# A change to a kernel

A Trainium2 kernel in raw Bass. Each change is traced through the code before it is run; then its result is given, and at the end why.

## The inputs

From the reference program:

~~~python
D_MODEL = 1024
BATCH = 1
SEQ = 4096
DEPTH = 1
CHUNK = 64
HEAD_DIM = 64
A_Q_HEADS = 8
A_KV_HEADS = 2
A_GROUP = A_Q_HEADS // A_KV_HEADS
A_WINDOW = 128
A_BACK_CHUNKS = A_WINDOW // CHUNK - 1
A_WIDTH = A_Q_HEADS * HEAD_DIM
A_KV_WIDTH = A_KV_HEADS * HEAD_DIM
B_HEADS = 8
B_BACK_CHUNKS = 8
B_MAX_REL = 128
B_WIDTH = B_HEADS * HEAD_DIM
N_BRANCHES = 2
ROT_DIM = HEAD_DIM // 4
ROPE_THETA = 500000.0
EPS = 1e-5
NEG_INF = -1e30
IN_SPLITS = [A_WIDTH, A_KV_WIDTH, A_KV_WIDTH, A_WIDTH,
             B_WIDTH, B_WIDTH, B_WIDTH, B_WIDTH,
             D_MODEL, D_MODEL]
IN_TOTAL = int(sum(IN_SPLITS))
kernel_name = "hybrid_swa_sink_chunked_relpos_block"
_drawn_inputs = setup_inputs
def setup_inputs(seed: int = 0) -> dict:
    key = jax.random.key(seed)
    ks = jax.random.split(key, 12)
    f32 = jnp.float32
    x = jax.random.normal(ks[0], (BATCH, SEQ, D_MODEL), f32)
    norm_g = 1.0 + 0.02 * jax.random.normal(ks[1], (DEPTH, D_MODEL), f32)
    w_in = jax.random.normal(ks[2], (DEPTH, D_MODEL, IN_TOTAL), f32) * D_MODEL ** -0.5
    a_sinks = 0.5 * jax.random.normal(ks[3], (DEPTH, A_Q_HEADS), f32)
    b_rel_bias = 0.1 * jax.random.normal(ks[4], (DEPTH, B_HEADS, 2 * B_MAX_REL + 1), f32)
    w_br_a = jax.random.normal(ks[5], (DEPTH, A_WIDTH, D_MODEL), f32) * A_WIDTH ** -0.5
    w_br_b = jax.random.normal(ks[6], (DEPTH, B_WIDTH, D_MODEL), f32) * B_WIDTH ** -0.5
    gate_bias = 0.02 * jax.random.normal(ks[7], (DEPTH, N_BRANCHES, D_MODEL), f32)
    w_out = jax.random.normal(ks[8], (DEPTH, D_MODEL, D_MODEL), f32) * D_MODEL ** -0.5
    final_g = 1.0 + 0.02 * jax.random.normal(ks[9], (D_MODEL,), f32)
    return {"x": x, "norm_g": norm_g, "w_in": w_in, "a_sinks": a_sinks,
            "b_rel_bias": b_rel_bias, "w_br_a": w_br_a, "w_br_b": w_br_b,
            "gate_bias": gate_bias, "w_out": w_out, "final_g": final_g}
def setup_inputs(seed=0):
    import zlib
    import numpy as np
    out = dict(_drawn_inputs(seed))
    spreads = {}
    factors = {'norm_g': 8.0, 'a_sinks': 8.0, 'b_rel_bias': 8.0, 'gate_bias': 8.0, 'final_g': 2.85}
    for name, (base, spread) in spreads.items():
        noise = np.random.default_rng([zlib.crc32(name.encode()), seed]).standard_normal(out[name].shape)
        drawn = base * np.exp(spread * noise) if base else spread * noise
        out[name] = __import__('jax').numpy.asarray(drawn.astype(out[name].dtype))
    for name, factor in factors.items():
        out[name] = (out[name] * factor).astype(out[name].dtype)
    return out
~~~

## The kernel

This version passes the check below. Parts that the changes do not touch are left out, as marked.

~~~python
import concourse.bass as bass
from concourse import mybir
import numpy as np
FP32 = mybir.dt.float32
FP32R = mybir.dt.float32r
BF16 = mybir.dt.bfloat16
ALU = mybir.AluOpType
ACT = mybir.ActivationFunctionType
AX = mybir.AxisListType
P = 128
D = 1024
KT = D // P
SEQ = 4096
BLK = 512
TT = BLK // P
NBLK = SEQ // BLK
HD = 64
PAIRS = 4
SETS = 2 * PAIRS
CHUNK = 64
A_KEYS = 2 * P
B_KEYS = 5 * P
B_HALF = B_KEYS // 2
BACK = B_KEYS // P - 1
NEG = -1e30
EPS = 1e-5
SCALE = HD ** -0.5
A_TILES = [0, 1, 2, 3, -1]
B_TILES = [-1, 0, -2, 1, -3, 2, -4, 3]
def key_tiles(head):
    return A_TILES if head < SETS else B_TILES
def queries_of(head, j):
    back = 1 if head < SETS else BACK
    t0, t1 = max(j, 0), min(TT - 1, j + back)
    return t0, t1 - t0 + 1
def weight_tiles():
    tiles = [("k", 0), ("v", 0)]
    for s in range(SETS):
        if s >= PAIRS:
            tiles += [("v", s), ("k", s)]
        tiles += [("q", s), ("z", s)]
    for d in range(KT):
        tiles += [("ga", d), ("gb", d), ("br", d)]
    return tiles + [("o", e) for e in range(KT)]
TILES = weight_tiles()
NW = len(TILES)
assert NW % 2 == 0
QUARTERS = 4
def block_plan():
    plan = []
    def tile(name, n):
        i = TILES.index((name, n))
        return [[("mm", i, c)] for c in range(QUARTERS - 1)] + [[("mm", i, QUARTERS - 1), ("job", name, n)]]
    def projections(s):
        if s == SETS:
            return tile("ga", 0) + tile("gb", 0)
        if s < PAIRS:
            q, z = tile("q", s), tile("z", s)
            return [*q, *z[:3], [*z[3], ("rope", s)]]
        k, v, q, z = (tile(n, s) for n in "kvqz")
        return [*v, *k[:2], [("turn_v", s), *k[2]], k[3], *q, *z]
    lead = [*tile("k", 0), *tile("v", 0), [("rope_k", 0)], *tile("q", 0), [("turn_v", 0)],
            *tile("z", 0), [("rope", 0)]]
    for t in range(TT):
        lead[2 * t + 1] = [*lead[2 * t + 1], ("square", t)]
        lead[2 * t + 4] = [*lead[2 * t + 4], ("finish", t)]
    for steps in lead:
        plan += steps
    plan += [("scores", 0, t) for t in range(TT)]
    slots = [(head, i) for head in range(2 * SETS) for i in range(len(key_tiles(head)))]
    due = {slot: [] for slot in slots}
    for s in range(1, SETS + 1):
        first, end = (0 if s == 1 else slots.index((2 * s - 3, 0)) + 3), (
            slots.index((2 * s - 1, 0)) if s < SETS else len(slots))
        fill = projections(s)
        for n, steps in enumerate(fill):
            due[slots[first + n * (end - first) // len(fill)]] += steps
    for head, i in slots:
        plan.append(("turn_p", head, i))
        if head + 1 < 2 * SETS and i < TT:
            plan.append(("scores", head + 1, i))
        plan += due[(head, i)]
        if i:
            plan.append(("values", head, i - 1))
        elif head:
            plan.append(("values", head - 1, len(key_tiles(head - 1)) - 1))
            if head % 2 == 0:
                plan.append(("gate", head // 2 - 1))
        if head % 2 and i == 0:
            plan.append(("denominators", head // 2))
        if head % 2 and i == 2:
            plan.append(("norm", head // 2))
    plan += [("values", 2 * SETS - 1, len(B_TILES) - 1), ("gate", SETS - 1)]
    for d in range(KT):
        if d:
            for steps in tile("ga", d) + tile("gb", d):
                plan += steps
        i = TILES.index(("br", d))
        plan += [("mm", i, 0), ("mm", i, 1), ("job", "ya", d), ("mm", i, 2), ("mm", i, 3), ("job", "yb", d)]
    plan.append(("fetch_rows",))
    for e in range(KT):
        if 1 <= e <= TT:
            plan.append(("next_norm", e - 1))
        for steps in tile("o", e):
            plan += steps
        if e:
            plan.append(("turn_o", e - 1))
        if 2 <= e <= TT + 1:
            plan += [("next_turn", e - 2, 0), ("next_turn", e - 2, 1)]
    plan.append(("turn_o", KT - 1))
    return plan
PLAN = block_plan()
def check_plan():
    order, inside, open_ = [], 0, None
    for step in PLAN:
        if step[0] == "mm":
            if step[2] == 0:
                order.append(step[1])
                inside = 0
            open_ = step[1] if step[2] < QUARTERS - 1 else None
        elif step[0] in USES_ACC and step[0] != "job" and open_ is not None:
            inside += 1
            assert inside < 2, step
    assert order == list(range(NW))
FIRST_X = 2 * TT
USES_ACC = ("job", "turn_v", "rope_k", "rope", "norm", "turn_o", "next_turn")
check_plan()
def numbered(steps, kinds):
    return {step: n for n, step in enumerate(s for s in steps if s[0] in kinds)}
JOB = numbered(PLAN, USES_ACC)
JOB_LAST = numbered([s for s in PLAN if s[0] != "next_turn"], USES_ACC)
NJOB = len(JOB)
assert NJOB % 2 == 0
TURN = {s[1:]: n for s, n in numbered(PLAN, ("turn_p",)).items()}
ROPE_NO = numbered(PLAN, ("rope_k", "rope"))
NTURN = len(TURN)
assert NTURN % 2 == 0
NUNIT = 2 * SETS * TT
NROPE = PAIRS + 1
NHIST = 2 + 2 * PAIRS
def program(nc, x, w, near, far, sinks, norm_g, final_g, gate_b, rope_tab, perm, eye, out):
    off = [(nc.sbuf_base + 63) // 64 * 64]
    def at(name, shape, dt, offset):
        return nc.alloc_sbuf_tensor_at(name, shape, dt, offset=offset)
    def sb(name, shape, dt=FP32):
        size = int(np.prod(shape[1:])) * (2 if dt == BF16 else 4)
        here = off[0]
        off[0] += (size + 63) // 64 * 64
        return at(name, shape, dt, here)
# ... lines 150 to 156 left out
    k_a = sb("k_a", [P, P + BLK])
# ... lines 158 to 169 left out
    probs = [at(f"probs{i}", [P, TT, B_KEYS], FP32, m_at + 4 * TT * B_KEYS * i) for i in range(2)]
# ... lines 171 to 173 left out
    pre_hi = at("pre_hi", [P, BLK], FP32R, pt_at + 12 * BLK)
    pre_lo = at("pre_lo", [P, BLK], FP32R, pt_at + 16 * BLK)
    pre_rot = at("pre_rot", [P, BLK], FP32, pt_at + 20 * BLK)
    assert pt_at + 24 * BLK <= off[0]
    bias = sb("bias", [P, 9, A_KEYS])
    g_in = sb("g_in", [P, D])
    g_out = sb("g_out", [P, D])
    cs = sb("cs", [P, 2, BLK])
    turned = [sb(f"turned{i}", [P, BLK]) for i in range(2)]
    th = sb("th", [P, 2, BLK])
    gate = sb("gate", [P, BLK])
    part = sb("part", [P, BLK])
    whole = sb("whole", [P, BLK])
    ident = sb("ident", [P, P])
    perm_raw = sb("perm_raw", [P, P])
    perm_r = sb("perm_r", [P, P], FP32R)
    far_sb = sb("far_sb", [P, 8])
    sink_sb = sb("sink_sb", [P, 8])
    gb_raw = sb("gb_raw", [P, 2 * KT])
    gb_half = sb("gb_half", [P, 2 * KT])
    sums = sb("sums", [P, 2, 2 * TT])
    negm = sb("negm", [P, 2, 2 * TT])
    mx = sb("mx", [P, 2])
# ... lines 197 to 204 left out
    acc = [nc.alloc_psum_tensor(f"acc{i}", [P, BLK], FP32) for i in range(2)]
    sc = [nc.alloc_psum_tensor(f"sc{i}", [P, 2, BLK], FP32) for i in range(2)]
    ps_pt = nc.alloc_psum_tensor("ps_pt", [P, BLK], FP32)
    ps_o = nc.alloc_psum_tensor("ps_o", [P, BLK], FP32)
# ... lines 209 to 213 left out
    acc_full = sem("acc_full")
    acc_free = [sem(f"acc_free{i}") for i in range(2)]
    scores_full = sem("scores_full")
    scores_shaped = sem("scores_shaped")
    max_ready = sem("max_ready")
    neg_ready = sem("neg_ready")
    probs_ready = sem("probs_ready")
# ... lines 221 to 256 left out
    N_CONSTS = 8
    def number(b, step):
        return (JOB_LAST if isinstance(b, int) and b == NBLK - 1 else JOB)[step]
    def job(b, step):
        return b * NJOB + (FIRST_X + number(b, step))
    def wait_full(eng, b, step):
        eng.wait_ge(acc_full, job(b, step) + 1)
    def freed(b, step):
        k = number(b, step)
        return acc_free[k % 2], b * (NJOB // 2) + ((FIRST_X + k) // 2 + 1)
    def wait_freed(eng, b, step):
        eng.wait_ge(*freed(b, step))
    def bank(b, step):
        return acc[number(b, step) % 2]
    def free(b, step):
        return acc_free[number(b, step) % 2]
    def unit(b, head, t):
        return b * NUNIT + (head * TT + t)
    def last_job(n):
        return ("job", "yb" if TILES[n][0] == "br" else TILES[n][0], TILES[n][1])
    def wait_tile_loaded(eng, b, n):
        eng.wait_ge(w_in[n % 2], 16 * (b * (NW // 2) + (n // 2 + 1)))
    def wait_tile_used(eng, b, n):
        if n < 0:
            b, n = b - 1, n + NW
        eng.wait_ge(acc_full, job(b, last_job(n)) + 1)
    def turn_wait(eng, b, k):
        if k < 0:
            b, k = b - 1, k + NTURN
        eng.wait_ge(pt_out[k % 2], b * (NTURN // 2) + (k // 2 + 1))
    def blocks(eng, body):
        body(0, True, False)
        with eng.Fori(1, NBLK - 1) as b:
            body(b, False, False)
        body(NBLK - 1, False, True)
    blk = nc.Block()
    with blk as block:
        @block.sync
        def _(sp):
            def load_w(b, n):
                if n >= NW:
                    b, n = b + 1, n - NW
                g = b * NW + n
                if not (isinstance(b, int) and g < 2):
                    sp.wait_ge(w_split, g - 1)
                sp.dma_start(w_raw[n % 2][:, :], w[n]).then_inc(w_in[n % 2], 16)
            def load_x(b, t):
                sp.dma_start(x_in[t % 2][:, :], x[bass.ds(b * BLK + t * P, P), :]).then_inc(x_came[t % 2], 16)
            def store(b, t):
                sp.wait_ge(o_done, b * TT + (t + 1))
                sp.dma_start(out[bass.ds(b * BLK + t * P, P), :], rows[:, t, :]).then_inc(out_sent, 16)
# ... lines 308 to 311 left out
            for dst, src in ((ident[:, :], eye), (perm_raw[:, :], perm), (g_in[:, :], norm_g),
                             (g_out[:, :], final_g), (bias[:, 0:8, :], near), (far_sb[:, :], far),
                             (sink_sb[:, :], sinks), (gb_raw[:, :], gate_b)):
                sp.dma_start(dst, src).then_inc(consts_in, 16)
            sp.dma_start(cs[:, :, :], rope_tab[0]).then_inc(cs_in, 16)
            for t in range(2, TT):
                sp.wait_ge(acc_full, 2 * (t - 1))
                load_x(0, t)
            def body(b, first, last):
                for step in PLAN:
                    if step[0] == "mm" and step[2] == 0 and not (last and step[1] + 2 >= NW):
# ... lines 323 to 326 left out
                    elif step[0] == "fetch_rows":
                        wait_full(sp, b, ("job", "yb", KT - 1))
                        sp.dma_start(rows[:, :, :],
                                     x[bass.ds(b * BLK, BLK), :].rearrange("(t p) d -> p t d", p=P)).then_inc(rows_in, 16)
# ... lines 331 to 343 left out
        def _(pool):
            def hold(semaphore, count):
                pool.wait_ge(semaphore, count)
                pool.sem_inc(pool_waited, 1)
            pool.memset(mhalf[:, :], -0.5).then_inc(zeroed, 1)
            pool.memset(k_a[:, 0:P], 0.0).then_inc(zeroed, 1)
            pool.memset(v_a[:, 0, :], 0.0).then_inc(zeroed, 1)
            pool.memset(k_b[:, :, 0:BLK], 0.0).then_inc(zeroed, 1)
            pool.memset(v_b[:, 0:TT, :], 0.0).then_inc(zeroed, 1)
            pool.wait_ge(zeroed, 5)
            def rsqrt(which, t, count, got, mid, done):
                hold(got, count)
                pool.tensor_scalar(var[:, which, t:t + 1], ssq[:, which, t:t + 1], 1.0 / D, EPS,
                                   ALU.mult, ALU.add).then_inc(mid, 1)
                hold(mid, count)
                pool.tensor_tensor(rstd[:, which, t:t + 1], var[:, which, t:t + 1], mhalf[:, :],
                                   ALU.pow).then_inc(done, 1)
            for t in range(TT):
                rsqrt(0, t, t + 1, x_ssq, x_var, x_rstd)
            def body(b, first, last):
                for step in PLAN:
                    if step[0] == "values" and not last:
# ... lines 366 to 370 left out
                        if s == PAIRS - 1:
                            pool.tensor_copy(k_a[:, 0:P], k_a[:, BLK:BLK + P]).then_inc(hist, 1)
                        else:
                            pool.tensor_copy(k_b[:, s - PAIRS, 0:BLK], k_b[:, s - PAIRS, BLK:2 * BLK]).then_inc(hist, 1)
# ... lines 375 to 386 left out
            blocks(pool, body)
            for t in range(TT):
                rsqrt(1, t, (NBLK - 1) * TT + (t + 1), o_ssq, o_var, o_rstd)
        @block.tensor
        def _(pe):
            pe.wait_ge(consts_ready, 1)
            def claim(b, step):
                k = number(b, step)
                pe.wait_ge(acc_free[k % 2], b * (NJOB // 2) + (FIRST_X + k) // 2)
            def wait_both(b, early, late):
                wait_freed(pe, b, late)
                if number(b, early) % 2 != number(b, late) % 2:
                    wait_freed(pe, b, early)
            def claim_with(b, step, source):
                claim(b, step)
                if number(b, source) % 2 != number(b, step) % 2:
                    wait_freed(pe, b, source)
            def turn_x(dst, t, half):
                for c in range(4):
                    k = 4 * half + c
                    mm = pe.transpose(dst[:, c * P:(c + 1) * P],
                                      x_in[t % 2][:, k * P:(k + 1) * P], ident[:, :])
                mm.then_inc(acc_full, 1)
            for t in range(TT):
                pe.wait_ge(x_normed, t + 1)
# ... lines 412 to 416 left out
            def products(b, first, n, c):
# ... lines 418 to 422 left out
                if c == 0:
                    pe.wait_ge(w_split, b * NW + (n + 1))
                if n == 0 and c == 0:
                    pe.wait_ge(acc_free[1], b * (NJOB // 2) + FIRST_X // 2)
                if branch and idx == 0 and c % 2 == 0:
                    pe.wait_ge(y_done, b * SETS + (PAIRS, SETS)[c // 2])
                if name == "o" and idx == 0:
                    pe.wait_ge(m_done, b * KT + 2 * (c + 1))
                src_hi, src_lo = (y_hi, y_lo) if branch else (m_hi, m_lo) if name == "o" else (h_hi, h_lo)
                dst = bank(b, target)
                for k in (2 * c, 2 * c + 1):
                    hi = w_hi[n % 2][:, k * P:(k + 1) * P]
                    lo = w_lo[n % 2][:, k * P:(k + 1) * P]
                    begin = k == 0 or branch and k == 4
                    end = k == KT - 1 or branch and k == 3
                    pe.matmul(dst[:, :], hi, src_hi[:, k, :], start=begin, stop=False)
                    pe.matmul(dst[:, :], hi, src_lo[:, k, :], start=False, stop=False)
                    mm = pe.matmul(dst[:, :], lo, src_hi[:, k, :], start=False, stop=end)
                if end:
                    mm.then_inc(acc_full, 1)
            def scores(b, first, head, t):
                s, hh = head // 2, head % 2
                g = head * TT + t
                if not (first and g < 2):
                    pe.wait_ge(probs_ready, b * NUNIT + (g - 1))
                a_branch = s < PAIRS
                if t == 0 and hh == 0:
                    if a_branch:
                        pe.wait_ge(rope_done, b * NROPE + (s + 2))
                        if not first:
                            pe.wait_ge(hist, (b - 1) * NHIST + 1)
                    else:
                        wait_both(b, ("job", "k", s), ("job", "q", s))
                        if not first:
                            pe.wait_ge(hist, (b - 1) * NHIST + (2 + 2 * (s - PAIRS) + 1))
                rows_ = slice(HD * hh, HD * hh + HD)
                lhs = q[s % 2][rows_, t * P:(t + 1) * P]
                if a_branch:
                    mm = pe.matmul(sc[g % 2][:, 0, 0:A_KEYS], lhs, k_a[rows_, t * P:t * P + A_KEYS],
                                   start=True, stop=True)
                else:
                    for c in range(2):
                        mm = pe.matmul(sc[g % 2][:, c, 0:B_HALF], lhs,
                                       k_b[rows_, s - PAIRS, t * P + c * B_HALF:t * P + (c + 1) * B_HALF],
                                       start=True, stop=True)
                mm.then_inc(scores_full, 1)
            def turn_p(b, first, head, i):
                k = TURN[(head, i)]
                if i == 0:
                    pe.wait_ge(probs_ready, unit(b, head, TT - 1) + 1)
                if not (first and k == 0):
                    turn_wait(pe, b, k - 1)
# ... lines 475 to 477 left out
                for t in range(t0, t0 + n):
                    r = j - t + back
                    mm = pe.transpose(ps_pt[:, (t - t0) * P:(t - t0 + 1) * P],
                                      probs[head % 2][:, t, r * P:(r + 1) * P], ident[:, :])
                mm.then_inc(pt_full, 1)
            def values(b, first, head, i):
                s, hh = head // 2, head % 2
                k = TURN[(head, i)]
                if i == 0 and hh == 0:
                    if s < PAIRS:
                        wait_freed(pe, b, ("turn_v", 0))
                        if not first:
                            pe.wait_ge(hist, (b - 1) * NHIST + 2)
                    else:
                        wait_freed(pe, b, ("turn_v", s))
                        if not first:
                            pe.wait_ge(hist, (b - 1) * NHIST + (2 + 2 * (s - PAIRS) + 2))
                    if not (first and s == 0):
                        pe.wait_ge(y_whole, b * SETS + s)
                turn_wait(pe, b, k)
                j = key_tiles(head)[i]
# ... lines 499 to 504 left out
                pe.matmul(ps_o[HD * hh:HD * hh + HD, t0 * P:(t0 + n) * P], v, probs_t[k % 2][:, 0:n * P],
                          start=(i == 0), stop=(i == len(key_tiles(head)) - 1),
                          skip_group_check=True).then_inc(pt_used, 1)
            def turn_four(b, step, src):
                for c in range(4):
                    mm = pe.transpose(bank(b, step)[:, c * P:(c + 1) * P], src[:, c * P:(c + 1) * P], ident[:, :])
                mm.then_inc(acc_full, 1)
            def body(b, first, last):
                for step in PLAN:
                    kind = step[0]
                    if kind == "mm":
                        products(b, first, step[1], step[2])
                    elif kind in ("rope", "rope_k"):
# ... lines 518 to 520 left out
                        pe.matmul(bank(b, step)[:, :], perm_r[:, :], pre_lo[:, :], start=False,
                                  stop=True).then_inc(acc_full, 1)
                    elif kind == "scores":
                        scores(b, first, step[1], step[2])
# ... lines 525 to 531 left out
                    elif kind == "norm":
                        claim(b, step)
                        pe.wait_ge(rows_ready, b * SETS + (step[1] + 1))
                        turn_four(b, step, part)
                    elif kind == "turn_o":
# ... lines 537 to 545 left out
        def _(act):
            def split_hi(b, n):
                if n == NW:
                    b, n = b + 1, 0
                wait_tile_loaded(act, b, n)
                if not (isinstance(b, int) and b == 0 and n < 2):
                    wait_tile_used(act, b, n - 2)
                act.activation(w_hi[n % 2][:, :], w_raw[n % 2][:, :], ACT.Copy).then_inc(w_hi_done, 1)
            def square_x(b, t):
                act.wait_ge(x_came[t % 2], 16 * (b * (TT // 2) + (t // 2 + 1)))
                if t:
                    act.wait_ge(x_ssq, b * TT + t)
                act.activation(junk[:, :], x_in[t % 2][:, :], ACT.Square,
                               accum_out=ssq[:, 0, t:t + 1]).then_inc(x_ssq, 1)
            def square_row(b, t):
                if t == 0:
                    wait_freed(act, b, ("turn_o", KT - 1))
                    act.wait_ge(acc_free[1 - number(b, ("turn_o", KT - 1)) % 2],
                                b * (NJOB // 2) + (FIRST_X + number(b, ("turn_o", KT - 1))) // 2)
                else:
                    act.wait_ge(o_ssq, b * TT + t)
                act.activation(junk[:, :], rows[:, t, :], ACT.Square,
                               accum_out=ssq[:, 1, t:t + 1]).then_inc(o_ssq, 1)
            def h_part(src, t, half):
                act.activation(h_hi[:, 4 * half:4 * half + 4, t * P:(t + 1) * P],
                               src[:, :].rearrange("p (c t) -> p c t", c=4), ACT.Copy).then_inc(h_hi_done, 1)
# ... lines 572 to 579 left out
            def job_done(b, first, step):
# ... lines 581 to 583 left out
                if name in ("k", "q") and idx < PAIRS:
# ... lines 585 to 587 left out
                    act.activation(pre[:, :], ps, ACT.Copy,
                                   scale=SCALE if name == "q" else 1.0).then_inc(free(b, step), 1)
                    wait_freed(act, b, step)
                    act.activation(pre_hi[:, :], pre[:, :], ACT.Copy).then_inc(rope_hi, 1)
                elif name == "k":
                    if not first:
                        act.wait_ge(hist, (b - 1) * NHIST + (2 + 2 * (idx - PAIRS) + 1))
                    act.activation(k_b[:, idx - PAIRS, BLK:2 * BLK], ps, ACT.Copy).then_inc(free(b, step), 1)
                elif name == "q":
                    act.activation(q[idx % 2][:, :], ps, ACT.Copy, scale=SCALE).then_inc(free(b, step), 1)
                elif name == "v":
                    act.activation(turned[0][:, :], ps, ACT.Copy).then_inc(free(b, step), 1)
                elif name == "z":
                    act.activation(th[:, 0, :], ps, ACT.Tanh, scale=0.5).then_inc(z_tanh, 1)
                elif name in ("ga", "gb"):
                    i = ("ga", "gb").index(name)
                    if name == "ga" and idx == 0:
                        wait_freed(act, b, ("job", "z", SETS - 1))
                    act.activation(th[:, i, :], ps, ACT.Tanh, scale=0.5,
                                   bias=gb_half[:, i * KT + idx:i * KT + idx + 1]).then_inc(free(b, step), 1)
                elif name == "yb":
                    act.wait_ge(m_whole, b * KT + (idx + 1))
                    act.activation(m_hi[:, idx, :], whole[:, :], ACT.Copy, scale=0.5).then_inc(m_hi_done, 1)
                elif name == "o":
                    act.activation(turned[idx % 2][:, :], ps, ACT.Copy).then_inc(free(b, step), 1)
            def body(b, first, last):
                for step in PLAN:
                    kind = step[0]
                    if kind == "mm" and step[2] == 0 and not (last and step[1] == NW - 1):
                        split_hi(b, step[1] + 1)
                    elif kind == "job" and step[1] != "ya":
                        job_done(b, first, step)
                    elif kind == "scores":
                        head, t = step[1:]
                        s, c = head // 2, 2 * t + head % 2
                        act.wait_ge(neg_ready, unit(b, head, t) + 1)
                        if head < SETS:
                            p_, s_ = probs[head % 2][:, t, 0:A_KEYS], sc[t % 2][:, 0, 0:A_KEYS]
                        else:
                            p_ = probs[head % 2][:, t, :].rearrange("p (c k) -> p c k", c=2)
                            s_ = sc[t % 2][:, :, 0:B_HALF]
                        act.activation(p_, s_, ACT.Exp, bias=negm[:, s % 2, c:c + 1],
                                       accum_out=sums[:, s % 2, c:c + 1]).then_inc(probs_ready, 1)
                    elif kind == "turn_p":
                        k = TURN[step[1:]]
                        if k % 2 == 0:
                            n = queries_of(step[1], key_tiles(step[1])[step[2]])[1] * P
                            act.wait_ge(pt_full, b * NTURN + (k + 1))
                            act.activation(probs_t[0][:, 0:n], ps_pt[:, 0:n], ACT.Copy).then_inc(pt_out[0], 1)
                    elif kind == "denominators" and step[1] < PAIRS:
                        s = step[1]
                        nm = negm[:, s % 2, :].rearrange("p (t h) -> p h t", h=2)
                        es = esink[:, :].rearrange("p (t h) -> p h t", h=2)
                        for hh in range(2):
                            head = s + PAIRS * hh
                            act.activation(es[:, hh, :], nm[:, hh, :], ACT.Exp,
                                           bias=sink_sb[:, head:head + 1]).then_inc(sink_exp, 1)
                    elif kind == "gate":
                        s = step[1]
                        act.wait_ge(y_whole, b * SETS + (s + 1))
                        if s == 0 and not first:
                            act.wait_ge(out_sent, b * (16 * TT))
                        act.activation(y_hi[:, s, :], whole[:, :], ACT.Copy).then_inc(y_hi_done, 1)
                    elif kind == "next_norm" and not last:
                        square_x(b + 1, step[1])
                    elif kind == "next_turn" and not last:
                        wait_full(act, b, step)
                        h_part(bank(b, step), step[1], step[2])
                    elif kind == "square" and not first:
                        square_row(b - 1, step[1])
            blocks(act, body)
            for t in range(TT):
                square_row(NBLK - 1, t)
        @block.vector
        def _(dve):
            def split_lo(b, n):
                if n == NW:
                    b, n = b + 1, 0
                dve.wait_ge(w_hi_done, b * NW + (n + 1))
                dve.tensor_tensor(w_lo[n % 2][:, :], w_raw[n % 2][:, :], w_hi[n % 2][:, :].bitcast(FP32),
                                  ALU.subtract).then_inc(w_split, 1)
            def norm_x(b, t):
                dve.wait_ge(x_rstd, b * TT + (t + 1))
                dve.scalar_tensor_tensor(out=x_in[t % 2][:, :], in0=x_in[t % 2][:, :], scalar=rstd[:, 0, t:t + 1],
                                         in1=g_in[:, :], op0=ALU.mult, op1=ALU.mult).then_inc(x_normed, 1)
            def finish(b, t):
                dve.wait_ge(o_rstd, b * TT + (t + 1))
                dve.scalar_tensor_tensor(out=rows[:, t, :], in0=rows[:, t, :], scalar=rstd[:, 1, t:t + 1],
                                         in1=g_out[:, :], op0=ALU.mult, op1=ALU.mult).then_inc(o_done, 1)
            def h_rest(src, t, half):
                hi = h_hi[:, 4 * half:4 * half + 4, t * P:(t + 1) * P]
                lo = h_lo[:, 4 * half:4 * half + 4, t * P:(t + 1) * P]
                return dve.tensor_tensor(lo, src[:, :].rearrange("p (c t) -> p c t", c=4), hi.bitcast(FP32),
                                         ALU.subtract)
            dve.wait_ge(consts_in, 16 * N_CONSTS)
            dve.tensor_copy(perm_r[:, :], perm_raw[:, :]).then_inc(c_dve, 1)
            dve.tensor_scalar(gb_half[:, :], gb_raw[:, :], 0.5, None, ALU.mult).then_inc(c_dve, 1)
            for h in range(8):
                dve.tensor_scalar(bias[:, h, :], bias[:, h, :], far_sb[:, h:h + 1], None,
                                  ALU.subtract).then_inc(c_dve, 1)
            dve.memset(bias[:, 8, :], 0.0).then_inc(c_dve, 1)
            dve.wait_ge(c_dve, 11)
            dve.memset(bias[0:CHUNK, :, A_KEYS - CHUNK:A_KEYS], NEG).then_inc(c_dve, 1)
            dve.memset(bias[:, 8, 0:CHUNK], NEG).then_inc(c_dve, 1)
            dve.memset(bias[CHUNK:P, 8, CHUNK:P], NEG).then_inc(c_dve, 1)
            dve.wait_ge(c_dve, 14)
            dve.memset(mx[:, :], 0.0).then_inc(consts_ready, 1)
            for t in range(TT):
                norm_x(0, t)
                if t == 0:
                    split_lo(0, 0)
                for half in range(2):
                    dve.wait_ge(h_hi_done, 2 * t + half + 1)
                    h_rest(acc[half], t, half).then_inc(acc_free[half], 1)
            def shape_scores(b, first, head, t):
                s_ = sc[t % 2]
                dve.wait_ge(scores_full, unit(b, head, t) + 1)
                if head < SETS:
                    c = P if first and t == 0 else 0
                    if c:
                        dve.memset(s_[:, 0, 0:c], NEG)
                    tab, dst = bias[:, 8, c:A_KEYS], s_[:, 0, c:A_KEYS]
                else:
                    c = P if first and t == 0 else 0
                    if first:
                        gone = (BACK - t) * P
                        dve.memset(s_[:, 0, 0:min(gone, B_HALF)], NEG)
                        if gone > B_HALF:
                            dve.memset(s_[:, 1, 0:gone - B_HALF], NEG)
                    else:
                        dve.memset(s_[CHUNK:P, 0, 0:CHUNK], NEG)
                    near0 = B_KEYS - A_KEYS - B_HALF
                    tab, dst = bias[:, head - SETS, c:A_KEYS], s_[:, 1, near0 + c:B_HALF]
                dve.tensor_tensor(dst, dst, tab, ALU.add).then_inc(scores_shaped, 1)
            def row_max(b, head, t):
                s, c = head // 2, 2 * t + head % 2
                nm = negm[:, s % 2, c:c + 1]
                dve.wait_ge(scores_shaped, unit(b, head, t) + 1)
                if head >= SETS:
                    dve.tensor_reduce(nm, sc[t % 2][:, :, 0:B_HALF], AX.XY, ALU.max, negate=True).then_inc(neg_ready, 1)
                    return
                a_head = s + PAIRS * (head % 2)
                dve.tensor_reduce(mx[:, 0:1], sc[t % 2][:, 0, 0:A_KEYS], AX.X, ALU.max).then_inc(max_ready, 1)
                dve.wait_ge(max_ready, b * (NUNIT // 2) + (head * TT + t + 1))
                dve.tensor_scalar(nm, mx[:, 0:1], sink_sb[:, a_head:a_head + 1], -1.0,
                                  ALU.max, ALU.mult).then_inc(neg_ready, 1)
            def job_done(b, first, step):
                name, idx = step[1:]
                ps = bank(b, step)[:, :]
                if name in ("k", "q") and idx < PAIRS:
                    no = ROPE_NO[("rope_k" if name == "k" else "rope", idx)]
                    dve.wait_ge(rope_hi, b * NROPE + (no + 1))
                    dve.tensor_tensor(pre_lo[:, :], pre[:, :], pre_hi[:, :].bitcast(FP32),
# ... lines 741 to 744 left out
                elif name == "z":
                    dve.wait_ge(z_tanh, b * SETS + (idx + 1))
                    dve.scalar_tensor_tensor(out=z[idx % 2][:, :], in0=th[:, 0, :], scalar=1.0, in1=ps,
                                             op0=ALU.add, op1=ALU.mult).then_inc(free(b, step), 1)
                elif name in ("ya", "yb"):
                    i = ("ya", "yb").index(name)
                    wait_freed(dve, b, ("job", ("ga", "gb")[i], idx))
                    wait_full(dve, b, step)
                    dst = (part, gate)[i]
                    dve.scalar_tensor_tensor(out=dst[:, :], in0=th[:, i, :], scalar=1.0, in1=ps,
                                             op0=ALU.add, op1=ALU.mult).then_inc(free(b, step), 1)
                    if i:
                        wait_freed(dve, b, step)
                        wait_freed(dve, b, ("job", "ya", idx))
                        dve.tensor_tensor(whole[:, :], part[:, :], gate[:, :], ALU.add).then_inc(m_whole, 1)
                        dve.wait_ge(m_hi_done, b * KT + (idx + 1))
                        dve.scalar_tensor_tensor(out=m_lo[:, idx, :], in0=whole[:, :], scalar=0.5,
                                                 in1=m_hi[:, idx, :].bitcast(FP32),
                                                 op0=ALU.mult, op1=ALU.subtract).then_inc(m_done, 1)
            def body(b, first, last):
                for step in PLAN:
                    kind = step[0]
# ... lines 767 to 770 left out
                    elif kind in ("rope", "rope_k"):
# ... lines 772 to 780 left out
                        dst = k_a[:, P:P + BLK] if kind == "rope_k" else q[s % 2][:, :]
                        dve.tensor_tensor(dst, pre[:, :], pre_rot[:, :], ALU.add).then_inc(rope_done, 1)
                    elif kind == "scores":
                        shape_scores(b, first, step[1], step[2])
# ... lines 785 to 791 left out
                    elif kind == "turn_v":
                        s = step[1]
                        wait_full(dve, b, step)
                        if not first:
                            dve.wait_ge(hist, (b - 1) * NHIST + (2 if s == 0 else 2 + 2 * (s - PAIRS) + 2))
                        c = (s - PAIRS) * P
                        dst = v_a[:, 1:1 + TT, :] if s == 0 else v_b[:, TT:2 * TT, c:c + P]
                        dve.tensor_copy(dst, bank(b, step)[:, :].rearrange("p (t c) -> p t c", t=TT)).then_inc(free(b, step), 1)
                    elif kind == "denominators":
                        s = step[1]
                        dve.wait_ge(probs_ready, unit(b, 2 * s + 1, TT - 1) + 1)
                        total = sums[:, s % 2, :]
                        if s < PAIRS:
# ... lines 805 to 808 left out
                        dve.reciprocal(rden[:, :], total).then_inc(rden_ready, 1)
                        dve.wait_ge(rden_ready, b * SETS + (s + 1))
                        dve.tensor_scalar(part[:, :].rearrange("p (n c) -> p n c", c=HD),
                                          rden[:, :].unsqueeze(2).to_broadcast([P, 2 * TT, HD]), 0.5, None,
# ... lines 813 to 818 left out
                    elif kind == "gate":
                        s = step[1]
                        head = 2 * s + 1
                        dve.wait_ge(pt_used, b * NTURN + (TURN[(head, len(key_tiles(head)) - 1)] + 1))
                        wait_freed(dve, b, ("norm", s))
                        dve.tensor_tensor(whole[:, :], ps_o[:, :], gate[:, :], ALU.mult).then_inc(y_whole, 1)
                        dve.wait_ge(y_hi_done, b * SETS + (s + 1))
                        dve.tensor_tensor(y_lo[:, s, :], whole[:, :], y_hi[:, s, :].bitcast(FP32),
                                          ALU.subtract).then_inc(y_done, 1)
# ... lines 828 to 850 left out
    tab = np.zeros((2, P, SEQ), np.float32)
    tab[0] = 1.0
# ... lines 853 to 860 left out
    tab = tab.reshape(2, P, NBLK, BLK).transpose(2, 1, 0, 3)
    return np.ascontiguousarray(tab), perm
def kernel(x, norm_g, w_in, a_sinks, b_rel_bias, w_br_a, w_br_b, gate_bias, w_out, final_g):
# ... lines 864 to 870 left out
    def columns(name, n):
        if name in ("ga", "gb"):
            return starts[name] + n * P + np.arange(P)
        if n >= PAIRS:
            return starts[name + "b"] + (n - PAIRS) * P + np.arange(P)
        if name in ("k", "v"):
            return starts[name + "a"] + np.arange(P)
        return starts[name + "a"] + a_ch[n * P:(n + 1) * P]
    branches = np.concatenate([w_br_a[0][a_ch], w_br_b[0]])
    tiles = []
# ... lines 881 to 902 left out
    args = {n: nc.dram_tensor(n, a.shape, mybir.dt.from_np(a.dtype), kind="ExternalInput").ap()
            for n, a in arrays.items()}
    args["out"] = nc.dram_tensor("out", (SEQ, D), FP32, kind="ExternalOutput").ap()
# ... lines 906 to 909 left out
~~~

## The check

Each version is built for the chip and then run in the instruction-level simulator with its race detector on. The run must end, and the outputs must be finite and agree with the reference within bounds. A version can fail by a data race, a semaphore race, a deadlock, NaN or inf, wrong values, a read of memory that it has not written, or a refusal by the build. The simulator fills memory that was never written with NaN and refuses most reads of bytes that still belong to an earlier tile.

## Change 1, to the kernel above

~~~diff
--- before.py
+++ after.py
@@ -34,45 +34,56 @@
     t0, t1 = max(j, 0), min(TT - 1, j + back)
     return t0, t1 - t0 + 1
 def weight_tiles():
-    tiles = [("k", 0), ("v", 0)]
-    for s in range(SETS):
-        if s >= PAIRS:
-            tiles += [("v", s), ("k", s)]
-        tiles += [("q", s), ("z", s)]
+    tiles = [(name, 0) for name in "kvqz"] + [(name, 1) for name in "qz"]
+    for group in ("q2 z2 v4", "q3 z3 k4", "q4 z4 v5", "q5 z5 k5", "q6 z6 v6 k6", "q7 z7 v7 k7"):
+        tiles += [(t[0], int(t[1])) for t in group.split()]
+    for d in range(AHEAD):
+        tiles += [("ga", d), ("gb", d)]
     for d in range(KT):
-        tiles += [("ga", d), ("gb", d), ("br", d)]
+        tiles.append(("br", d))
+        if d + AHEAD < KT:
+            tiles += [("ga", d + AHEAD), ("gb", d + AHEAD)]
     return tiles + [("o", e) for e in range(KT)]
+AHEAD = 2
 TILES = weight_tiles()
 NW = len(TILES)
-assert NW % 2 == 0
+assert NW % 2 == 0 and len(set(TILES)) == NW
 QUARTERS = 4
 def block_plan():
     plan = []
     def tile(name, n):
         i = TILES.index((name, n))
         return [[("mm", i, c)] for c in range(QUARTERS - 1)] + [[("mm", i, QUARTERS - 1), ("job", name, n)]]
-    def projections(s):
-        if s == SETS:
-            return tile("ga", 0) + tile("gb", 0)
-        if s < PAIRS:
-            q, z = tile("q", s), tile("z", s)
-            return [*q, *z[:3], [*z[3], ("rope", s)]]
-        k, v, q, z = (tile(n, s) for n in "kvqz")
-        return [*v, *k[:2], [("turn_v", s), *k[2]], k[3], *q, *z]
-    lead = [*tile("k", 0), *tile("v", 0), [("rope_k", 0)], *tile("q", 0), [("turn_v", 0)],
-            *tile("z", 0), [("rope", 0)]]
+    def tiles(first, last):
+        return [g for t in TILES[TILES.index(first):TILES.index(last) + 1] for g in tile(*t)]
+    def then(groups, *steps):
+        return groups[:-1] + [[*groups[-1], *steps]]
+    lead = [*tile("k", 0), *tile("v", 0), [("rope_k", 0)], *tile("q", 0), [("turn_v", 0)], *tile("z", 0)]
     for t in range(TT):
         lead[2 * t + 1] = [*lead[2 * t + 1], ("square", t)]
         lead[2 * t + 4] = [*lead[2 * t + 4], ("finish", t)]
+    lead.append([("rope", 0)])
+    for t, steps in enumerate(tile("q", 1)):
+        lead.append([*steps, ("scores", 0, t)])
     for steps in lead:
         plan += steps
-    plan += [("scores", 0, t) for t in range(TT)]
     slots = [(head, i) for head in range(2 * SETS) for i in range(len(key_tiles(head)))]
     due = {slot: [] for slot in slots}
-    for s in range(1, SETS + 1):
-        first, end = (0 if s == 1 else slots.index((2 * s - 3, 0)) + 3), (
-            slots.index((2 * s - 1, 0)) if s < SETS else len(slots))
-        fill = projections(s)
+    turn_v = {s: [("turn_v", s)] for s in range(PAIRS, SETS)}
+    windows = [
+        ((0, 0), (1, 0), then(tiles(("z", 1), ("z", 1)), ("rope", 1))),
+        ((1, 0), (3, 0), [*then(tiles(("q", 2), ("z", 2)), ("rope", 2)), *tile("v", 4)]),
+        ((3, 0), (5, 0), [turn_v[4], *then(tiles(("q", 3), ("z", 3)), ("rope", 3)), *tile("k", 4)]),
+        ((5, 0), (7, 0), tiles(("q", 4), ("v", 5))),
+        ((7, 0), (9, 0), [turn_v[5], *tiles(("q", 5), ("k", 5))]),
+        ((9, 0), (11, 0), [*tiles(("q", 6), ("v", 6)), turn_v[6], *tile("k", 6)]),
+        ((11, 0), (13, 0), [*tiles(("q", 7), ("v", 7)), turn_v[7], *tile("k", 7)]),
+        ((13, 0), (15, 4), tiles(("ga", 0), ("gb", AHEAD - 1))),
+        ((15, 4), None, [[("mm", TILES.index(("br", 0)), 0)],
+                         [("mm", TILES.index(("br", 0)), 1), ("job", "ya", 0)]]),
+    ]
+    for start, end, fill in windows:
+        first, end = slots.index(start), slots.index(end) if end else len(slots)
         for n, steps in enumerate(fill):
             due[slots[first + n * (end - first) // len(fill)]] += steps
     for head, i in slots:
@@ -92,21 +103,27 @@
             plan.append(("norm", head // 2))
     plan += [("values", 2 * SETS - 1, len(B_TILES) - 1), ("gate", SETS - 1)]
     for d in range(KT):
+        i = TILES.index(("br", d))
         if d:
-            for steps in tile("ga", d) + tile("gb", d):
+            plan += [("mm", i, 0), ("mm", i, 1), ("job", "ya", d)]
+        plan += [("mm", i, 2), ("mm", i, 3), ("job", "yb", d)]
+        if d + AHEAD < KT:
+            for steps in tiles(("ga", d + AHEAD), ("gb", d + AHEAD)):
                 plan += steps
-        i = TILES.index(("br", d))
-        plan += [("mm", i, 0), ("mm", i, 1), ("job", "ya", d), ("mm", i, 2), ("mm", i, 3), ("job", "yb", d)]
     plan.append(("fetch_rows",))
     for e in range(KT):
-        if 1 <= e <= TT:
-            plan.append(("next_norm", e - 1))
-        for steps in tile("o", e):
+        for c, steps in enumerate(tile("o", e)):
             plan += steps
+            if c == 0 and 1 <= e <= TT:
+                plan.append(("next_norm", e - 1))
+            if c == 1 and 2 <= e <= TT + 1:
+                plan += [("next_turn", e - 2, 0)]
+            if c == 2 and e < TT:
+                plan.append(("next_square", e))
         if e:
             plan.append(("turn_o", e - 1))
         if 2 <= e <= TT + 1:
-            plan += [("next_turn", e - 2, 0), ("next_turn", e - 2, 1)]
+            plan += [("next_turn", e - 2, 1)]
     plan.append(("turn_o", KT - 1))
     return plan
 PLAN = block_plan()
@@ -180,7 +197,7 @@
     g_out = sb("g_out", [P, D])
     cs = sb("cs", [P, 2, BLK])
     turned = [sb(f"turned{i}", [P, BLK]) for i in range(2)]
-    th = sb("th", [P, 2, BLK])
+    th = sb("th", [P, 2 * AHEAD, BLK])
     gate = sb("gate", [P, BLK])
     part = sb("part", [P, BLK])
     whole = sb("whole", [P, BLK])
@@ -272,6 +289,11 @@
         return acc_free[number(b, step) % 2]
     def unit(b, head, t):
         return b * NUNIT + (head * TT + t)
+    def score_tile(head, t):
+        g = head * TT + t
+        if head < SETS:
+            return sc[g % 2][:, g // 2 % 2, 0:A_KEYS]
+        return sc[g % 2][:, :, 0:B_HALF]
     def last_job(n):
         return ("job", "yb" if TILES[n][0] == "br" else TILES[n][0], TILES[n][1])
     def wait_tile_loaded(eng, b, n):
@@ -443,9 +465,9 @@
             def scores(b, first, head, t):
                 s, hh = head // 2, head % 2
                 g = head * TT + t
-                if not (first and g < 2):
-                    pe.wait_ge(probs_ready, b * NUNIT + (g - 1))
                 a_branch = s < PAIRS
+                if not (first and g < 4):
+                    pe.wait_ge(probs_ready, b * NUNIT + (g - 1 if g == 0 or not a_branch else max(g - 3, 0)))
                 if t == 0 and hh == 0:
                     if a_branch:
                         pe.wait_ge(rope_done, b * NROPE + (s + 2))
@@ -458,7 +480,7 @@
                 rows_ = slice(HD * hh, HD * hh + HD)
                 lhs = q[s % 2][rows_, t * P:(t + 1) * P]
                 if a_branch:
-                    mm = pe.matmul(sc[g % 2][:, 0, 0:A_KEYS], lhs, k_a[rows_, t * P:t * P + A_KEYS],
+                    mm = pe.matmul(score_tile(head, t), lhs, k_a[rows_, t * P:t * P + A_KEYS],
                                    start=True, stop=True)
                 else:
                     for c in range(2):
@@ -603,7 +625,7 @@
                     i = ("ga", "gb").index(name)
                     if name == "ga" and idx == 0:
                         wait_freed(act, b, ("job", "z", SETS - 1))
-                    act.activation(th[:, i, :], ps, ACT.Tanh, scale=0.5,
+                    act.activation(th[:, 2 * (idx % AHEAD) + i, :], ps, ACT.Tanh, scale=0.5,
                                    bias=gb_half[:, i * KT + idx:i * KT + idx + 1]).then_inc(free(b, step), 1)
                 elif name == "yb":
                     act.wait_ge(m_whole, b * KT + (idx + 1))
@@ -622,11 +644,10 @@
                         s, c = head // 2, 2 * t + head % 2
                         act.wait_ge(neg_ready, unit(b, head, t) + 1)
                         if head < SETS:
-                            p_, s_ = probs[head % 2][:, t, 0:A_KEYS], sc[t % 2][:, 0, 0:A_KEYS]
+                            p_ = probs[head % 2][:, t, 0:A_KEYS]
                         else:
                             p_ = probs[head % 2][:, t, :].rearrange("p (c k) -> p c k", c=2)
-                            s_ = sc[t % 2][:, :, 0:B_HALF]
-                        act.activation(p_, s_, ACT.Exp, bias=negm[:, s % 2, c:c + 1],
+                        act.activation(p_, score_tile(head, t), ACT.Exp, bias=negm[:, s % 2, c:c + 1],
                                        accum_out=sums[:, s % 2, c:c + 1]).then_inc(probs_ready, 1)
                     elif kind == "turn_p":
                         k = TURN[step[1:]]
@@ -648,7 +669,7 @@
                         if s == 0 and not first:
                             act.wait_ge(out_sent, b * (16 * TT))
                         act.activation(y_hi[:, s, :], whole[:, :], ACT.Copy).then_inc(y_hi_done, 1)
-                    elif kind == "next_norm" and not last:
+                    elif kind == "next_square" and not last:
                         square_x(b + 1, step[1])
                     elif kind == "next_turn" and not last:
                         wait_full(act, b, step)
@@ -705,8 +726,8 @@
                 if head < SETS:
                     c = P if first and t == 0 else 0
                     if c:
-                        dve.memset(s_[:, 0, 0:c], NEG)
-                    tab, dst = bias[:, 8, c:A_KEYS], s_[:, 0, c:A_KEYS]
+                        dve.memset(score_tile(head, t)[:, 0:c], NEG)
+                    tab, dst = bias[:, 8, c:A_KEYS], score_tile(head, t)[:, c:A_KEYS]
                 else:
                     c = P if first and t == 0 else 0
                     if first:
@@ -724,10 +745,10 @@
                 nm = negm[:, s % 2, c:c + 1]
                 dve.wait_ge(scores_shaped, unit(b, head, t) + 1)
                 if head >= SETS:
-                    dve.tensor_reduce(nm, sc[t % 2][:, :, 0:B_HALF], AX.XY, ALU.max, negate=True).then_inc(neg_ready, 1)
+                    dve.tensor_reduce(nm, score_tile(head, t), AX.XY, ALU.max, negate=True).then_inc(neg_ready, 1)
                     return
                 a_head = s + PAIRS * (head % 2)
-                dve.tensor_reduce(mx[:, 0:1], sc[t % 2][:, 0, 0:A_KEYS], AX.X, ALU.max).then_inc(max_ready, 1)
+                dve.tensor_reduce(mx[:, 0:1], score_tile(head, t), AX.X, ALU.max).then_inc(max_ready, 1)
                 dve.wait_ge(max_ready, b * (NUNIT // 2) + (head * TT + t + 1))
                 dve.tensor_scalar(nm, mx[:, 0:1], sink_sb[:, a_head:a_head + 1], -1.0,
                                   ALU.max, ALU.mult).then_inc(neg_ready, 1)
@@ -751,7 +772,7 @@
                     wait_freed(dve, b, ("job", ("ga", "gb")[i], idx))
                     wait_full(dve, b, step)
                     dst = (part, gate)[i]
-                    dve.scalar_tensor_tensor(out=dst[:, :], in0=th[:, i, :], scalar=1.0, in1=ps,
+                    dve.scalar_tensor_tensor(out=dst[:, :], in0=th[:, 2 * (idx % AHEAD) + i, :], scalar=1.0, in1=ps,
                                              op0=ALU.add, op1=ALU.mult).then_inc(free(b, step), 1)
                     if i:
                         wait_freed(dve, b, step)
~~~

### Trace

1. Hunks in order.
 - `weight_tiles`: new tile order, `AHEAD = 2`, a uniqueness assert.
 - `block_plan`: the lead gains `q 1` and interleaved `scores 0`; nine explicit fill windows; a two-deep `ga`/`gb` lead; `ya 0` moved before the last gate; the `o` loop gains `next_square` and splits `next_turn`.
 - `th`: from 2 to 4 planes of 2 KiB per partition.
 - `score_tile`: A heads rotate over the four banks of `sc`.
 - PE `scores`: the `probs_ready` threshold becomes g-3 for A, g-1 for B.
 - ACT: `th` index, Exp source, `square_x` keyed on `next_square`.
 - DVE: `shape_scores`, `row_max` and the `ya`/`yb` `th` index.

2. Tile list. Leading tiles 6, groups 3·4 + 2·4 = 20 minus one k/v imbalance check: "q2 z2 v4", "q3 z3 k4", "q4 z4 v5", "q5 z5 k5" give 12, and "q6 z6 v6 k6", "q7 z7 v7 k7" give 8. Total 26, then 16 `ga`/`gb`, 8 `br`, 8 `o`: NW = 58, even. Each branch-B set has one v, k, q, z, so the uniqueness assert holds.

3. Score banks. With TT = 4, g%2 = t%2. Units 0..3 use sc[0][0], sc[1][0], sc[0][1], sc[1][1]; unit 4 reuses sc[0][0] and waits for count 1, which is unit 0's Exp. Unit 17 waits for 14, unit 13's Exp. At g = 32 the wait is 31, covering units 28 and 30, the last users of both banks of sc[0]; g = 33 waits for 32, covering unit 31. In a later block g = 0 waits for b·NUNIT-1, which covers the last even unit, and g = 1..3 wait for b·NUNIT. DVE and ACT use the same `score_tile`, so every engine follows PE to the right bank. The rotation is sound.

4. `th` reuse. `ga` d+2 writes plane 2·(d%2), which `ya` d read. On ACT, `job yb d` comes first and does `act.wait_ge(m_whole, b * KT + (idx + 1))`; m_whole follows a wait for both the freed `ya` and `yb`. That closes it. The `z` tanh uses plane 0, and `ga 0` waits for `z 7` to be freed.

5. `ya 0` early. Its products end at slot (15,6). It writes `part`, last read by PE's `norm 7` transpose at (15,2). DVE waits for `ya 0`'s acc_full, raised by a later PE matmul, and the Trainium skill's TensorE page says matmuls complete in program order. `gate` is written by `yb 0`, after the `gate 7` step on DVE. Closed.

6. Rotary windows. `rope 2` is fill group 7 of 12 over 10 slots from (1,0): offset 5, slot (2,0), before `scores(4,0)` at slot (3,0). Its target q[0] was last read by `scores(1,3)` at slot (0,3). `rope 3` lands before slot (5,0), where `scores(6,0)` stands. Both hold.

7. Does each B set's first score still wait for its keys? The line is `wait_both(b, ("job", "k", s), ("job", "q", s))`, with parameters named early and late:
 `wait_freed(pe, b, late)` and then `if number(b, early) % 2 != number(b, late) % 2: wait_freed(pe, b, early)`.
 With equal parity only `q` is awaited, which covers `k` only when `k` has the lower number. Before the change `k` always preceded `q`.
 - s = 4: k4 is in window (3,0)-(5,0), q4 in (5,0)-(7,0); k first, so covered.
 - s = 5: window (7,0)-(9,0) holds turn_v 5, then q5, z5, k5: 13 groups. The slots are 5 of head 7 and 8 of head 8, also 13, so one group per slot. `job q 5` falls at (7,4), `job z 5` at (8,3), `job k 5` at (8,7). `norm 3` is at (7,2), before `job q 5`; no other accumulator step lies between. Numbers are n, n+1, n+2: q5 and k5 share parity and k5 is later. The wait is for q5's increment only, one short of k5's on that `acc_free`.
 - s = 6: q6 ends at (9,2), followed by norm 4, z6, v6, turn_v 6, k6: difference 5, so both are awaited. s = 7 has the same shape with norm 5.

8. Does anything else order k5 before `scores(10,0)`? ACT writes `k_b[:, 1, BLK:2 * BLK]` in `job k 5` at (8,7). PE then issues `values(8,6)`, `turn_p(9,0)` and `scores(10,0)`, whose `t = 0` operands cover k_b columns 0..639, including 512..639 of that write.
 - `probs_ready` for g = 40 asks 39, i.e. unit 38, whose Exp precedes k5's copy on ACT. `turn_p(9,0)` asks for unit 39's Exp, issued at (8,3), again earlier.
 - `turn_wait(47)` concerns odd turn 47, while ACT's branch copies only `k % 2 == 0`; 46, ACT's latest, is before the k5 job.
 - `hist` refers to block b-1 and is skipped in the first block.
 - The next `mm` (q6, with its accumulator and w_split waits) stands after `scores(10,0)` in slot (9,0).
 So ACT's write and PE's read of `k_b` have no edge. The omitted lines of `turn_p` stand in for the tile indices `j`, `t0`, `n` and `back`, judging by the names used next; an unseen extra wait there cannot be ruled out.

9. `o` loop. At e = 2: c = 0 gives `next_norm 1`; c = 1 `next_turn(0,0)`; c = 2 `next_square 2`; then `job o 2`, `turn_o 1`, `next_turn(0,1)`. ACT's `square_x(b+1, 2)` waits on `x_came[0]` for row tile 2, which lands in `x_in[2 % 2]`, the buffer `next_turn(0,1)` still has to transpose. Those loads' SP lines are left out. A load held until that transpose would form a cycle: ACT stops before `job o 2`; numbering from `job o 1` = m, `turn_o 0` is m+1, `next_turn(0,0)` m+2, `job o 2` m+3, `next_turn(0,1)` m+5, so the last needs the bank that stalled ACT has to free. A load not held so overwrites rows still to be read. Either way this is a second fault, at the end of block 0.

10. Remaining places. `th` grows by 4 KiB per partition; the total cannot be formed. Turning v after a window boundary keeps `claim_with` and its source earlier than the step. `score_tile(...)[:, 0:c]` is a plain slice of a PSUM view, fp32, on DVE: legal.

11. Ranking. The missing k5 edge is independent of schedule and arises midway through block 0, at `scores(10,0)`. The `x_in` cycle of step 9 is reached only at the end of that block and could present as a hang if the race is not reported. The forecast is a data race on `k_b` first, with a deadlock as the main alternative.

Verdict before the run: it fails with a data race (chance of passing: 4 in 100).

### Result

The version failed with a data race.

~~~text
RaceCondition: Single-core race (core 0)
WRITE(k_b_57) without proper synchronization with prior op READ(k_b_57) which is PE instruction #687, but this WRITE is only synchronized with PE instructions through #680.
Prior Instruction I-1912 :  PE Matmult out=[dt.float32@sc0_set+512:[[1024, 128], [1, 320]]] in=[dt.float32@k_b_57_set+1344:[[4096, 64], [1, 320]], dt.float32@q1_62_set:[[512, 64], [1, 128]]] start_tensor_calc=True stop_tensor_calc=True tile_size=(64, 128) tile_position=(0, 0)  update:S[scores_full]++1
Current Instruction I-9182 : ACT Activation wait:S[acc_full]>=38 out=[dt.float32@k_b_57_set+1536:[[4096, 128], [1, 512]]] in=[dt.float32@acc1_set:[[512, 128], [1, 512]], 0, 1, 0] func=ActivationFunctionType.Copy  update:S[acc_free1]++1
~~~

## Trying a fix

Steps 7 and 8 found this: PE #687, I-1912, is `scores(10,0)` reading `k_b` from 1344; ACT I-9182 is `job k 5` writing from 1536 and raising `acc_free1`. `wait_both` must await the higher number. Step 9's printed two-buffer order also needs squares 2 and 3 after `next_turn`.

~~~diff
--- before.py
+++ after.py
@@ -119,5 +119,5 @@
             if c == 1 and 2 <= e <= TT + 1:
                 plan += [("next_turn", e - 2, 0)]
-            if c == 2 and e < TT:
+            if c == 2 and e < 2:
                 plan.append(("next_square", e))
         if e:
@@ -125,4 +125,6 @@
         if 2 <= e <= TT + 1:
             plan += [("next_turn", e - 2, 1)]
+        if 2 <= e < TT:
+            plan.append(("next_square", e))
     plan.append(("turn_o", KT - 1))
     return plan
@@ -417,4 +419,5 @@
                 pe.wait_ge(acc_free[k % 2], b * (NJOB // 2) + (FIRST_X + k) // 2)
             def wait_both(b, early, late):
+                early, late = sorted((early, late), key=lambda step: number(b, step))
                 wait_freed(pe, b, late)
                 if number(b, early) % 2 != number(b, late) % 2:
~~~

Sorting by number makes equal parity await k5, whose copy precedes `scores(10,0)` in plan order, so no cycle arises. Squares 2 and 3 now follow the transposes that release their `x_in` buffer, and still precede their `next_norm`. `next_square` takes no accumulator number, so counts and space stay. The remaining risk is the left-out SP and Pool lines: they likely key loads and rsqrt on steps that keep their places, but another hidden fault is possible. Chance of passing: 80 in 100.

The patched version passed the check.

The run confirms that the two changes together remove the race and let every block end; the patched version was not run on a chip. The sort cures the `k_b` fault, since PE now waits for k5's copy. No run tested the `next_square` change alone, so step 9's cycle is not proven, and its load lines are left out. That change gives up issuing squares 2 and 3 inside their `o` tiles.

## Why change 1 failed

One wait covers two jobs on a shared `acc_free` only when it names the higher-numbered one; this follows from the code. In the earlier kernel each B set's k job came directly before its q job, so their parities differed and both were awaited.

A chip would be harmed. The Trainium skill's architecture page says engines synchronise only through semaphores, so stale or unwritten keys could be scored.

The trace in hindsight. The forecast was right. Step 7 decided it: equal parity with k5 last, "one short of k5's". Step 8 ruled out other edges, and its doubt about left-out `turn_p` lines is settled: no hidden wait ordered the pair.

Step 9 rested partly on left-out SP load lines. Its cycle at the end of block 0 was not run. The patched version does not have that order: `next_square` 2 and 3 come after both halves of `next_turn` for row tiles 0 and 1.

To carry over. When a schedule change reorders producers, recheck any wait helper that infers completion of one job from a later job sharing its semaphore: compute the new job numbers and parities for each set.
